# A change to a kernel

A Trainium2 kernel in Tile. Each change is traced through the code before it is run; then its result is given, and at the end why.

## The inputs

From the reference program:

~~~python
D_MODEL = 1024
BATCH = 1
SEQ = 1024
DEPTH = 2
N_EVEN = (DEPTH + 1) // 2
N_ODD = DEPTH // 2
CONV_WIDTH = D_MODEL // 2
CONV_KERNEL = 31
SSM_WIDTH = D_MODEL // 2
SSM_GROUP = 16
SSM_GROUPS = SSM_WIDTH // SSM_GROUP
SSM_STATE = 64
EVEN_IN = 3 * CONV_WIDTH + 2 * SSM_WIDTH
EVEN_MIX = CONV_WIDTH + SSM_WIDTH
ATTN_HEAD_DIM = 128
ATTN_PATTERNS = ((128, 1), (512, 4), (2048, 16))
N_PATTERNS = len(ATTN_PATTERNS)
HEADS_PER_PATTERN = D_MODEL // ATTN_HEAD_DIM
ATTN_QKV = N_PATTERNS * HEADS_PER_PATTERN * ATTN_HEAD_DIM
ATTN_WIDTH = HEADS_PER_PATTERN * ATTN_HEAD_DIM
ODD_IN = 3 * ATTN_QKV + ATTN_WIDTH
ATTN_SCALE = ATTN_HEAD_DIM ** -0.5
ROPE_THETA = 10000.0
EPS = 1e-6
NEG_INF = -1e30
kernel_name = "hybrid_conv_s5_dilated_attn_trunk"
~~~

The reference program's inputs, by name, type and shape:

~~~text
x: float32 [1, 1024, 1024]
c: float32 [1, 1024]
positions: int32 [1, 1024]
mod_w: float32 [2, 1024, 3072]
mod_b: float32 [2, 3072]
norm_w: float32 [2, 1024]
even_w_in: float32 [1, 1024, 2560]
conv_dw_w: float32 [1, 31, 512]
conv_dw_b: float32 [1, 512]
conv_ln_w: float32 [1, 512]
conv_ln_b: float32 [1, 512]
ssm_lam_re: float32 [1, 32, 64]
ssm_lam_im: float32 [1, 32, 64]
ssm_log_dt: float32 [1, 32]
ssm_b_re: float32 [1, 32, 64, 16]
ssm_b_im: float32 [1, 32, 64, 16]
ssm_c_re: float32 [1, 32, 16, 64]
ssm_c_im: float32 [1, 32, 16, 64]
ssm_d: float32 [1, 512]
ssm_glu_w: float32 [1, 512, 512]
ssm_glu_b: float32 [1, 512]
even_w_out: float32 [1, 1024, 1024]
attn_w_in: float32 [1, 1024, 10240]
attn_q_norm_w: float32 [1, 128]
attn_k_norm_w: float32 [1, 128]
attn_w_out: float32 [1, 1024, 1024]
~~~

## The kernel

This version passes the check below. Parts that the changes do not touch are left out, as marked.

~~~python
import math
from contextlib import ExitStack, contextmanager
import numpy as np
import concourse.bass as bass
import concourse.tile as tile
from concourse import mybir
F32 = mybir.dt.float32
F32R = mybir.dt.float32r
I32 = mybir.dt.int32
AF = mybir.ActivationFunctionType
ALU = mybir.AluOpType
AX = mybir.AxisListType
PSUM = bass.MemoryType.PSUM
# ... lines 14 to 19 left out
def _cols():
    if not _COLS:
        o = 0
        for name, n in (("norm_w", 16), ("mod_b", 48), ("conv_b", 4), ("ln_w", 4),
                        ("ln_b", 4), ("glu_b", 4), ("d_skip", 4), ("lam_re", 16), ("lam_im", 16),
                        ("log_dt", 16), ("c_re", 256), ("c_im", 256),
                        ("hsel", 16), ("csel", 8), ("chunk", 128)):
            _COLS[name] = (o, n)
            o += n
        _COLS["_"] = (o, 0)
    return _COLS
# ... lines 31 to 39 left out
def split_parts(v, bits, n):
    out = []
    for i in range(n - 1):
        e = math.floor(math.log2(abs(v)))
        q = 2.0 ** (e - bits + 1)
        p = round(v / q) * q
        out.append(p)
# ... lines 47 to 52 stand in the diff
        self.stop0 = stop0
        self.seq = {}
        nc = self.nc
        self.consts = ctx.enter_context(tc.tile_pool(name="consts", bufs=1))
        self.up = ctx.enter_context(tc.tile_pool(name="up", bufs=1))
        self.dram = ctx.enter_context(tc.tile_pool(name="dram", bufs=1, space=DRAM))
    def u(self, name, dt=F32, shape=None, tag="u"):
        t = self.up.tile([128, 1024], dt, tag=tag, name=name, bufs={"u": 20, "cv": 5, "mw": 1}[tag])
        shape = shape or [128, 1024]
        n = math.prod(shape[1:])
        t = t[:, 0:n]
        if len(shape) == 2:
            return t
        d = {f"a{i}": v for i, v in enumerate(shape[1:])}
        return t.rearrange("p (" + " ".join(d) + ") -> p " + " ".join(d), **d)
    @contextmanager
    def prio(self, base):
        tc = self.tc
        old = tc.cur_priority
        tc.cur_priority = base + self.seq.get(base, 0)
        start = tc.cur_priority
        yield
        self.seq[base] = self.seq.get(base, 0) + tc.cur_priority - start
        tc.cur_priority = old
    def prep(self):
        nc = self.nc
        cols = _cols()
        n = cols["_"][0]
        self.cx0 = self.ctx.enter_context(ExitStack())
        self.c0 = self.cx0.enter_context(self.tc.tile_pool(name="c0", bufs=1))
        self.pk = self.c0.tile([128, n], F32, name="pk")
# ... lines 84 to 87 left out
        self.ident = self.consts.tile([128, 128], F32, name="ident")
        nc.sync.dma_start(self.ident, self.I["ident"])
        self.P = {k: self.pk[:, o:o + m] for k, (o, m) in cols.items() if k != "_"}
        self.cb = self.c0.tile([128, 1024], F32, name="cb")
        with self.prio(-550000):
            nc.sync.dma_start(self.cb[0:1], self.I["c"])
            self.ccol = self.c0.tile([128, 8], F32, name="ccol")
            nc.sync.dma_start(self.ccol, self.I["ccol"])
        self.ones = self.consts.tile([128, 128], F32, name="ones")
# ... lines 97 to 103 stand in the diff
        pos = self.c0.tile([128, 8], I32, name="pos")
        nc.sync.dma_start(pos, self.I["pos"])
        self.posf = self.c0.tile([128, 8], F32, name="posf")
        nc.vector.tensor_copy(self.posf, pos)
        self.bzd = self.dram.tile([4, 128, 1024], F32, name="bzd")
        self.Ud = self.dram.tile([4, 8, 16, 8, 128], F32, name="Ud")
        self.Cd = self.dram.tile([4, 8, 16, 8, 128], F32, name="Cd")
        self.Dd = self.dram.tile([4, 8, 16, 8, 128], F32, name="Dd")
        self.x1d = self.dram.tile([8, 128, 1024], F32, name="x1d")
# ... lines 113 to 119 stand in the diff
        t = lambda s, dt=F32: pool.tile(shape, dt, tag="ex" + s, name=nm + s, bufs=2 if s == "r" else 1)
        yc, n, f, r = t("y"), t("n"), t("f"), t("r")
        v.tensor_scalar(yc, y, 170.0, -170.0, ALU.min, ALU.max)
# ... lines 123 to 154 left out
    def rsqrt_parts(self, pool, ps, w, nm, out, scale=1.0, tag="e"):
# ... lines 156 to 158 left out
        nc.scalar.activation(out, ps, AF.Abs_reciprocal_sqrt, scale=scale, bias=self.eps)
# ... lines 160 to 165 left out
    def rsqrt(self, *a, **k):
        for _ in self.rsqrt_parts(*a, **k):
            pass
        return a[4]
    def split(self, hi, lo, src, heng="scalar", leng="vector"):
# ... lines 171 to 175 left out
        getattr(nc, leng).tensor_tensor(lo, src, hi.bitcast(F32), op=ALU.subtract)
    def affine(self, hi, lo, x, g, rs, sh, eng="vector"):
        nc = self.nc
        nc.vector.scalar_tensor_tensor(x, x, g, rs, ALU.mult, ALU.mult)
        nc.scalar.activation(hi, x, AF.Identity, bias=sh)
        self.rest(lo, x, sh, hi, eng)
# ... lines 182 to 188 left out
    def mm3(self, ps, lh, ll, rh, rl, first, last):
        mm = self.nc.tensor.matmul
        mm(ps, lhsT=lh, rhs=rh, start=first, stop=False)
        mm(ps, lhsT=lh, rhs=rl, start=False, stop=False)
        mm(ps, lhsT=ll, rhs=rh, start=False, stop=last)
# ... lines 194 to 219 stand in the diff
            wp = cx.enter_context(tc.tile_pool(name="w0", bufs=2))
            pp = cx.enter_context(tc.tile_pool(name="ps0", bufs=3, space=PSUM))
            ep = cx.enter_context(tc.tile_pool(name="e0", bufs=4))
# ... lines 223 to 231 stand in the diff
                return ep.tile([128, 512], F32, tag="e", name=name)
            wt = {}
            def load_w(*a):
                with self.prio(-200000):
                    if a[0] not in raws:
                        fetch_w(*a)
                    split_w(a[0])
            raws = {}
            def fetch_w(j, src, kt):
                raws[j] = wp.tile([128, kt, 128], F32, tag="raw", name=f"wr{j}", bufs=3)
                nc.sync.dma_start(raws[j].rearrange("p k n -> p (k n)"), src)
            def split_w(j):
                raw = raws.pop(j)
                hi = wp.tile(list(raw.shape), F32R, tag="wh", name=f"wh{j}")
                lo = wp.tile(list(raw.shape), F32R, tag="wl", name=f"wl{j}")
                self.split(hi, lo, raw)
                wt[j] = (hi, lo)
# ... lines 249 to 257 left out
            with tc.tile_pool(name="start", bufs=8) as sp, order:
# ... lines 259 to 272 left out
                def add(k):
                    for h in range(2):
                        nc.vector.tensor_tensor(sq[k, h], sq[k, h], sq[k + 1, h], op=ALU.add)
# ... lines 276 to 282 stand in the diff
                def split_u(k):
                    if k < 4:
                        hi, lo = (wp.tile([128, 2, 384], F32R, tag=f"w{i}", name=f"wu{i}{k}") for i in "hl")
                    else:
                        hi, lo = (self.u(f"wu{i}{k}", F32R, [128, 2, 384], "mw" if (i, k) == ("l", 6) else "u")
# ... lines 288 to 295 left out
                    for i in range(0 if k else 2):
                        self.split(hi[:, i], lo[:, i], raw[:, i], leng="gpsimd")
                        yield
                def mods(m):
# ... lines 300 to 306 stand in the diff
                        nc.tensor.matmul(sh[:, m % 2, m:m + 1], lhsT=w[:, k], rhs=self.ccol[:, k:k + 1],
# ... lines 308 to 341 left out
                for h in range(2):
                    for k in (6, 7):
                        nc.tensor.matmul(st[h], lhsT=self.ones, rhs=sq[k, h], start=False, stop=(k == 7))
# ... lines 345 to 351 stand in the diff
                    if k == 0:
                        parts = [self.rsqrt_parts(ep, st[h], 512, f"rs{h}", rsb[:, H(h)]) for h in range(2)]
                        mods(8)
                        shift(0)
                        next(parts[0])
                        first = split_u(0)
# ... lines 358 to 380 left out
                    for h in range(2):
                        place(k, h, wu[k], hh[k][:, H(h)], hl[k][:, H(h)])
                for j in (15, 4):
# ... lines 384 to 515 stand in the diff
                else:
# ... lines 517 to 556 stand in the diff
        self.slabs = {}
        with self.prio(-150000):
            for i in range(4):
                raw = self.u(f"fr{i}", shape=[128, 2, 384], tag="cv")
# ... lines 561 to 597 stand in the diff
        x, n = xn[:, 0], xn[:, 1]
        nc.vector.tensor_tensor(x, self.posf.unsqueeze(2).to_broadcast([128, 8, 64]),
                                self.inv.unsqueeze(1).to_broadcast([128, 8, 64]), op=ALU.mult)
        self.reduce_angle(x, n)
        self.sincos(x, n, x, n)
        nc.sync.dma_start(self.rd[0], x)
        nc.sync.dma_start(self.rd[1], n)
    def layer1(self):
        nc, tc, I = self.nc, self.tc, self.I
# ... lines 607 to 609 left out
        with ExitStack() as cx:
            cp = cx.enter_context(tc.tile_pool(name="c1", bufs=1, reuse_waits="tile"))
            w2 = cx.enter_context(tc.tile_pool(name="w2", bufs=2, reuse_waits="tile"))
            rp = cx.enter_context(tc.tile_pool(name="raw1", bufs=3, reuse_waits="tile"))
            qp = cx.enter_context(tc.tile_pool(name="qkv", bufs=3, reuse_waits="tile"))
            ap_ = cx.enter_context(tc.tile_pool(name="att", bufs=2, reuse_waits="tile"))
            pj = cx.enter_context(tc.tile_pool(name="pj", bufs=3, space=PSUM, reuse_waits="tile"))
            pt = cx.enter_context(tc.tile_pool(name="pt", bufs=2, space=PSUM, reuse_waits="tile"))
            psS = cx.enter_context(tc.tile_pool(name="psS", bufs=1, space=PSUM, reuse_waits="tile"))
            psO = cx.enter_context(tc.tile_pool(name="psO", bufs=2, space=PSUM, reuse_waits="tile"))
            pk = cp.tile([128, _cols1()["_"][0]], F32, name="pk1")
# ... lines 621 to 626 left out
            mh = cp.tile([128, 2], F32, name="mh")
# ... lines 628 to 643 left out
            def at(step, order, fn, *a):
                jobs.setdefault(step, []).append((order, len(jobs.get(step, [])), lambda: fn(*a)))
# ... lines 646 to 691 left out
                box["st"] = psS.tile([128, 512], F32, tag="S", name="st")
# ... lines 693 to 704 left out
                    gp.tensor_tensor(x, x, box["rs"], op=ALU.mult)
                else:
                    v.scalar_tensor_tensor(x, x, self.g[1][k], box["rs"], ALU.mult, ALU.mult)
# ... lines 708 to 794 left out
                    st[h] = ap_.tile([128, 32], F32, tag="st", name=f"st{h}")
# ... lines 796 to 805 left out
                ps = psS.tile([128, 128 * len(ks)], F32, tag="S", name="S")
# ... lines 807 to 820 left out
                E = ap_.tile([128, 512], F32, tag="E", name="E")
# ... lines 822 to 834 left out
            def ptrans2(h, kind, t):
                w = 128 * len(unit(kind, t))
                PT = ap_.tile([128, 512], F32, tag="PT", name="PT")
# ... lines 838 to 842 left out
            def pv1(h, kind, t):
                key, i, n = okey(h, kind, t)
                PT = box.pop(("P", h, kind, t))
# ... lines 846 to 870 left out
            def merge2(h):
                sT = ap_.tile([32, 128], F32, tag="sT", name="sT", bufs=1)
                v.tensor_copy(sT, box.pop(("st", h)))
                sd = self.sd[h]
                nc.sync.dma_start(sd, sT)
                R = ap_.tile([8, 4, 128], F32, tag="R", name="R", bufs=1)
# ... lines 877 to 884 left out
                M = ap_.tile([8, 128], F32, tag="M", name="M", bufs=1)
# ... lines 886 to 919 left out
                th = ap_.tile([128, 512], F32, tag="E", name="th")
# ... lines 921 to 993 left out
                    op[n] = pool.tile([128, 512], F32, tag=tag, name="po")
# ... lines 995 to 997 left out
            def fetch_x(n):
                m, b = units[n]
                xr[n] = ap_.tile([128, 512], F32, tag=("E", "PT")[n % 2], name="xr")
                nc.sync.dma_start(xr[n], self.x1d[m][:, b * 512:b * 512 + 512])
# ... lines 1002 to 1045 left out
        nc, P, cp = self.nc, self.P, self.c0
# ... lines 1047 to 1063 left out
        nc, P, cp, t16 = self.nc, self.P, self.c0, self.t16
# ... lines 1065 to 1067 left out
        pr, pi = cp.tile([128, 9, 16], F32, name="pr"), cp.tile([128, 9, 16], F32, name="pi")
        self.pr, self.pi = pr, pi
# ... lines 1070 to 1097 left out
        lr, li, ar, ai = P["lam_re"], P["lam_im"], pr[:, 1], pi[:, 1]
        v.tensor_tensor(den, lr, lr, op=ALU.mult)
# ... lines 1100 to 1108 left out
        v.tensor_tensor(kr, nr, lr, op=ALU.mult)
# ... lines 1110 to 1116 left out
        v.tensor_tensor(ki, ai, lr, op=ALU.mult)
# ... lines 1118 to 1139 left out
        self.quarter = cp.tile([128, 1], F32, name="quarter")
        nc.gpsimd.memset(self.quarter, TURN / 4)
        yield
    def ssm_params(self):
        nc, P = self.nc, self.P
        cp = self.c0
        gp = nc.gpsimd
        pr, pi, kr, ki = self.pr, self.pi, self.kr, self.ki
# ... lines 1148 to 1151 left out
        sh = [128, 16, 16]
# ... lines 1153 to 1171 left out
        self.bbd = [cp.tile([128, 4, 2, 32], F32, name=f"bbd{i}") for i in range(1)]
        for i in range(1):
# ... lines 1174 to 1181 stand in the diff
            for j in range(3):
                mm(p[j, h], lhsT=w[0][:, f[j]], rhs=hi, start=(k == 0), stop=False)
            for j in range(3):
                mm(p[j, h], lhsT=w[1][:, f[j]], rhs=hi, start=False, stop=False)
            for j in range(3):
                mm(p[j, h], lhsT=w[0][:, f[j]], rhs=lo, start=False, stop=(k == 7))
        return p, place
    def ssm_u(self, j, p):
        nc = self.nc
        ut = self.S(f"ut{j}", shape=[128, 8, 128], tag="cv")
        for h in range(2):
            nc.scalar.activation(ut[:, :, h * 64:(h + 1) * 64], p[j, h].rearrange("p (c t) -> p t c", t=8),
                                 AF.Copy)
        nc.sync.dma_start(self.Ud[j].rearrange("g h t c -> (g h) t c"), ut)
# ... lines 1196 to 1202 stand in the diff
        gp, v = nc.gpsimd, nc.vector
        qs = slice(4 * j, 4 * j + 4)
        T = L(f"T{j}", "T", [128, 2, 4, 128], 2)
        n = L(f"TS{j}", "t2", [128, 4, 128], 3)
        sh = [128, 4, 128]
# ... lines 1208 to 1214 left out
        nc.scalar.activation(y, y, AF.Sin, scale=-TURN, bias=self.quarter)
        sh = [128, 4, 8, 16]
# ... lines 1217 to 1233 left out
        pk = ps(f"pk{j}", [128, 128])
        for q in range(4):
            for i in range(2):
                nc.tensor.matmul(pk[32 * q:32 * q + 32], lhsT=bd[:, q, i],
                                 rhs=HC[:, i, q].rearrange("p t h -> p (t h)"), start=(i == 0), stop=(i == 1),
                                 tile_position=(0, 32 * q))
# ... lines 1240 to 1243 left out
        nc.sync.dma_start(self.Kd[j], kp)
        M = L(f"M{j}", "M", [128, 8, 128])
# ... lines 1246 to 1251 stand in the diff
        tg = L(f"GS{j}", "t2", sh, 3)
        br = self.bbr[:, qs].unsqueeze(3).to_broadcast(sh)
        bi = self.bbi[:, qs].unsqueeze(3).to_broadcast(sh)
# ... lines 1255 to 1262 left out
        for i in range(2):
            pg = ps(f"pgt{j}{i}")
            for q in range(4):
# ... lines 1266 to 1271 stand in the diff
            for i, s in enumerate((sr, si)):
                nc.tensor.matmul(s[o:o + 64, q * 128:(q + 1) * 128], lhsT=GT[:, i, q, o:o + 64], rhs=U[:, g],
# ... lines 1274 to 1281 left out
        v.tensor_tensor(W[:, 1], r4(sr), s, op=ALU.mult)
# ... lines 1283 to 1291 stand in the diff
        V, W, c, s = V[:, :, :, 0:127], W[:, :, :, 0:127], c[:, :, 0:127], s[:, :, 0:127]
        v.tensor_tensor(xs[:, 0], W[:, 0], c, op=ALU.mult)
        v.tensor_tensor(V[:, 0], W[:, 1], s, op=ALU.mult)
        v.tensor_tensor(xs[:, 1], W[:, 0], s, op=ALU.mult)
# ... lines 1296 to 1301 stand in the diff
            d = [py[b][:, q * 128:(q + 1) * 128] for b in range(2)]
            for b in range(2):
                nc.tensor.matmul(d[b], lhsT=M[:, 2 * q + b], rhs=U[:, 2 * q + b], start=True, stop=False)
# ... lines 1305 to 1309 left out
        for b in range(2):
            nc.scalar.activation(Y[:, b::2], py[b].rearrange("p (g c) -> p g c", g=4), AF.Copy)
        for t in range(8):
            nc.sync.dma_start(self.Yd[j][:, :, t].rearrange("g h c -> h g c"), Y[16 * t:16 * t + 16])
# ... lines 1314 to 1319 stand in the diff
    tok = p // 512 * 512 + p // 32 % 4 * 128 + p % 32 * 4 + p // 128 % 4
    n = np.arange(128)
    return tok, n % 32 * 4 + n // 32
def lay_out(inp):
# ... lines 1324 to 1329 left out
    pk = np.zeros((128, n), f)
# ... lines 1331 to 1368 left out
    d = {
# ... lines 1370 to 1377 left out
        "pack": pk,
# ... lines 1379 to 1385 stand in the diff
        "wo0": tl(a["even_w_out"][0]).reshape(8, 128, 1024),
        "wqkv": qkv.reshape(8, 3, 128, 8, 384),
# ... lines 1388 to 1409 left out
~~~

## The check

Each version is built for the chip and then run in the instruction-level simulator with its race detector on. The run must end, and the outputs must be finite and agree with the reference within bounds. A version can fail by a data race, a semaphore race, a deadlock, NaN or inf, wrong values, a read of memory that it has not written, or a refusal by the build. The simulator fills memory that was never written with NaN and refuses most reads of bytes that still belong to an earlier tile. Tile gives a tile its slot at its first write; tiles of one tag take their slots in the order in which the code first writes them, while other ready work may be reordered; a deadlock over slots is found when the kernel is built.

## Change 1, to the kernel above

~~~diff
--- before.py
+++ after.py
@@ -47,6 +47,7 @@
         v -= p
     out.append(float(np.float32(v)))
     return out
+MODR = ((0, 16), (0, 20), (1, 8), (1, 12), (1, 0), (1, 4), (1, 16), (1, 20))
 class Trunk:
     def __init__(self, ctx, tc, I, out, stop0=False):
         self.ctx, self.tc, self.nc, self.I, self.out = ctx, tc, tc.nc, I, out
@@ -97,7 +98,7 @@
         nc.vector.memset(self.ones, 1.0 / 1024.0)
         self.eps = self.consts.tile([128, 1], F32, name="eps")
         nc.vector.memset(self.eps, EPS)
-        self.mod = [[self.consts.tile([128, 1], F32, name=f"mod{i}_{m}") for m in range(24)] for i in range(2)]
+        self.mod = [[self.consts.tile([128, 1], F32, name=f"mod0_{m}") for m in range(16)] + [None] * 8, [None] * 24]
         self.rd = self.dram.tile([2, 128, 8, 64], F32, name="rd")
         self.inv = self.c0.tile([128, 64], F32, name="inv")
         nc.sync.dma_start(self.inv, self.I["inv"])
@@ -113,7 +114,9 @@
         self.od = self.dram.tile([8, 128, 1024], F32, name="od")
         self.sd = self.dram.tile([8, 32, 128], F32, name="sd")
         self.ad = self.dram.tile([8, 2, 8, 128], F32, name="ad")
-        self.g = [[self.consts.tile([128, 1], F32, name=f"g{i}_{m}") for m in range(8)] for i in range(2)]
+        self.g1 = self.consts.tile([128, 8], F32, name="g1")
+        self.g = [[self.consts.tile([128, 1], F32, name=f"g0_{m}") for m in range(8)],
+                  [self.g1[:, m:m + 1] for m in range(8)]]
     def exp_acc(self, pool, y, shape, nm):
         nc = self.nc
         v = nc.vector
@@ -194,26 +197,46 @@
     def dot_c(self, out, w, c):
         self.nc.vector.tensor_tensor_reduce(out=w, in0=w, in1=self.cb[:, c], scale=1.0, scalar=0.0, op0=ALU.mult,
                                             op1=ALU.add, accum_out=out)
-    def mod_scale(self, layer, m):
+    def mod_scale(self, m):
         if 8 <= m < 16:
+            nw = _cols()["norm_w"][0] + m - 8
+            self.nc.vector.scalar_tensor_tensor(self.g[0][m - 8], self.mod[0][m], 1.0, self.pk[:, nw:nw + 1],
+                                                ALU.add, ALU.mult)
+    def mod_bias(self, layer, m, n=1):
+        o = _cols()["mod_b"][0] + layer * 24 + m
+        return self.pk[:, o:o + n]
+    def mod_rows(self, ps, pr):
+        nc = self.nc
+        w = self.u("mw", tag="mw").rearrange("p (i m n) -> p i m n", i=2, m=4)
+        crep = self.cb[:, 0:256].rearrange("p (k n) -> p k n", k=8)
+        rows = self.cb[:, 256:384]
+        p = pr("pr")[:, 0:128]
+        for n, (layer, m) in enumerate(MODR):
+            for q in range(4):
+                for i in range(2):
+                    nc.sync.dma_start(w[:, i], self.I["mod_r"][n, 2 * q + i])
+                yield
+                for i in range(2):
+                    k = 2 * q + i
+                    for j in range(4):
+                        nc.tensor.matmul(p[32 * j:32 * j + 32], lhsT=crep[:, k], rhs=w[:, i, j], start=(k == 0),
+                                         stop=(k == 7), tile_position=(0, 32 * j))
+            nc.scalar.activation(rows, p, AF.Copy)
+            self.mod_late = (ps, rows, layer, m)
+    def mod_turn(self):
+        if self.mod_late is None:
+            return
+        ps, rows, layer, m = self.mod_late
+        self.mod_late = None
+        nc = self.nc
+        c = ps(f"mc{layer}{m}")[:, 0:4]
+        nc.tensor.matmul(c, lhsT=rows, rhs=self.ident[:, 0::32], start=True, stop=True)
+        t = self.consts.tile([128, 4], F32, name=f"mod{layer}_{m}")
+        nc.vector.tensor_tensor(t, c, self.mod_bias(layer, m, 4), op=ALU.add)
+        self.mod[layer][m:m + 4] = [t[:, j:j + 1] for j in range(4)]
+        if layer and 8 <= m < 16:
             nw = _cols()["norm_w"][0] + layer * 8 + m - 8
-            self.nc.vector.scalar_tensor_tensor(self.g[layer][m - 8], self.mod[layer][m], 1.0, self.pk[:, nw:nw + 1],
-                                                ALU.add, ALU.mult)
-    def mod_bias(self, layer, m):
-        o = _cols()["mod_b"][0] + layer * 24 + m
-        return self.pk[:, o:o + 1]
-    def mod_cols(self, cols):
-        nc = self.nc
-        w = self.u("mw", tag="mw")
-        for layer, m in cols:
-            h = self.c0.tile([128, 2], F32, tag="mh", name="mh", bufs=2)
-            for i in range(2):
-                c = slice(512 * i, 512 * i + 512)
-                nc.sync.dma_start(w[:, c], self.I["mod_w"][layer, m][:, c])
-                self.dot_c(h[:, i:i + 1], w[:, c], c)
-            nc.vector.scalar_tensor_tensor(self.mod[layer][m], h[:, 0:1], h[:, 1:2], self.mod_bias(layer, m),
-                                           ALU.add, ALU.add)
-            self.mod_scale(layer, m)
+            nc.vector.scalar_tensor_tensor(self.g1[:, m - 8:m - 4], t, 1.0, self.pk[:, nw:nw + 4], ALU.add, ALU.mult)
     def layer0(self):
         nc, tc, I = self.nc, self.tc, self.I
         with self.cx0 as cx:
@@ -223,9 +246,11 @@
             self.wp, self.pp, self.ep = wp, pp, ep
             S = self.S = self.u
             def ps(name, shape=None, tag="ps"):
-                return pp.tile(shape or [128, 512], F32, tag=tag, name=name)
+                return pp.tile(shape or [128, 512], F32, tag=tag, name=name, bufs={"ps": 3, "pm": 2}[tag])
             def pm(name, shape=None):
                 return ps(name, shape, "pm")
+            def pr(name):
+                return pp.tile([128, 512], F32, tag="pr", name=name, bufs=1)
             def pc(name):
                 return pp.tile([128, 2, 512], F32, tag="pc", name=name, bufs=1)
             def E(name):
@@ -276,7 +301,7 @@
                         nc.tensor.matmul(st[h], lhsT=self.ones, rhs=sq[k, h], start=(k == 0), stop=False)
                 def fetch_m(m):
                     mw[m] = sp.tile([128, 1024], F32, tag="m", name=f"mw0_{m}")
-                    nc.sync.dma_start(mw[m], I["mod_w"][0, m] if m > 7 else I["shift0"][m])
+                    nc.sync.dma_start(mw[m], I["scale0"][m - 8] if m > 7 else I["shift0"][m])
                 def fetch_u(k):
                     raws["u", k] = sp.tile([128, 2, 384], F32, tag="m", name=f"wur{k}")
                     nc.sync.dma_start(raws["u", k].rearrange("p a b -> p (a b)"), I["wu"][k // 2])
@@ -300,7 +325,7 @@
                     c = self.mod[0][m]
                     self.dot_c(c, mw[m], slice(0, 1024))
                     nc.vector.tensor_tensor(c, c, self.mod_bias(0, m), op=ALU.add)
-                    self.mod_scale(0, m)
+                    self.mod_scale(m)
                 def shift(m):
                     w = mw[m].rearrange("p (k n) -> p k n", k=8)
                     for k in range(8):
@@ -345,7 +370,7 @@
                 rsb = sp.tile([128, 1024], F32, name="rsb", bufs=1)
                 self.csel = self.c0.tile([128, 8], F32, name="csel")
                 sh = pc("sh")
-                pu, place = self.ssm_u_psum(ps, pm)
+                pu, place = self.ssm_u_psum(ps, pm, pr)
                 for k in range(8):
                     hh.append(self.u(f"h0h{k}", F32R))
                     hl.append(self.u(f"h0l{k}", F32R))
@@ -384,132 +409,205 @@
                     split_w(j)
                 nc.vector.tensor_copy(self.csel, self.P["csel"])
             self.ssm_params()
-            def proj(j, evac):
-                if j not in wt:
-                    load_w(j, I["w0"][j], 8)
-                hi, lo = wt.pop(j)
-                for h in range(2):
-                    p = ps(f"pj{j}_{h}")
-                    s = slice(h * 512, (h + 1) * 512)
-                    for k in range(8):
-                        self.mm3(p, hi[:, k], lo[:, k], hh[k][:, s], hl[k][:, s], k == 0, k == 7)
-                    evac(h, p)
+            nc.vector.tensor_copy(self.cb[:, 0:256].rearrange("p (k n) -> p k n", k=8),
+                                  self.ccol.unsqueeze(2).to_broadcast([128, 8, 32]))
+            cx.enter_context(tc.manual_schedule(engines={mybir.EngineType.DVE, mybir.EngineType.Activation,
+                                                         mybir.EngineType.PE}))
+            seq = [15]
+            for j in range(4):
+                seq += [4 + j, j]
+            seq += [16, 17, 18, 19, "g0", "g1", "g2", "g3", 8, 9, 10, 11]
+            seq += [f"o{m}b" for m in range(5)] + [f"o{m}a" for m in range(5)]
+            seq += [f"o{m}" for m in range(5, 8)] + [f"p{m}" for m in range(8)]
+            def source(key):
+                if isinstance(key, int):
+                    return I["w0"][key], 8
+                m = int(key[1])
+                if key[0] == "g":
+                    return I["glu_w"][m], 4
+                w = I["wo0"][m]
+                return (w, 8) if len(key) == 2 else ((w[:, 0:512], 4) if key[2] == "a" else (w[:, 512:1024], 4))
+            fetched = [3]
+            def begin(i):
+                if i + 1 < len(seq) and seq[i + 1] not in wt:
+                    split_w(seq[i + 1])
+                while fetched[0] < min(i + 5, len(seq)):
+                    with self.prio(-200000):
+                        fetch_w(seq[fetched[0]], *source(seq[fetched[0]]))
+                    fetched[0] += 1
             sx = cx.enter_context(ExitStack())
             self.sp = sx.enter_context(tc.tile_pool(name="ssm", bufs=1))
-            ysg = [None] * 4
-            us = [self.ssm_u(j, pu) for j in range(3)]
-            last = {}
-            proj(15, lambda h, p: last.update({(3, h): p}))
-            us.append(self.ssm_u(3, last))
-            for j in range(4):
-                self.ssm_quarter(j, us[j], pm, ysg)
-            cut = lambda a, b: a.rearrange("p (t c) -> p t c", t=8)[:, :, b * 64:b * 64 + 64]
+            ysg, acc, us = [None] * 4, [None] * 4, [None] * 4
+            for j in range(3):
+                us[j] = self.ssm_u(j, pu)
+            cutb = lambda a, b: a.rearrange("p (t c) -> p t c", t=8)[:, :, b * 64:b * 64 + 64]
             late = lambda a: a.rearrange("p (c t) -> p t c", t=8)
             short = lambda a: a.rearrange("p (t c) -> p t c", t=8)
-            acc = []
+            mods = [None]
+            self.mod_late = None
+            def mod_step():
+                if mods[0] is None:
+                    mods[0] = self.mod_rows(ps, pr)
+                next(mods[0], None)
+            side = {}
+            def at(t, fn, *a):
+                side.setdefault(t, []).append(lambda: fn(*a))
+            quarter = [self.ssm_quarter(j, us, pm, ysg) for j in range(4)]
+            conv = [None] * 4
+            at(1, self.rope_tables)
             for j in range(4):
-                sg = [None, None]
-                at = S(f"at{j}", tag="cv")
-                def ev_gate(h, p):
-                    sg[h] = E(f"sg{j}_{h}")
-                    nc.scalar.activation(short(sg[h]), late(p), AF.Sigmoid)
-                def ev_a(h, p):
-                    nc.vector.tensor_tensor(cut(at, h), late(p), short(sg[h]), op=ALU.mult)
-                proj(4 + j, ev_gate)
-                proj(j, ev_a)
-                acc.append(self.conv(j, at, pc))
-            def ev_bz(h, p):
-                t = E("z")
-                nc.scalar.activation(short(t), late(p), AF.Silu)
-                nc.sync.dma_start(self.bzd[j][:, h * 512:(h + 1) * 512], t)
-            for j in range(4):
-                proj(16 + j, ev_bz)
-            with self.prio(400000):
-                self.mod_cols([(0, m) for m in range(16, 24)] + [(1, m) for m in range(24)])
-                self.rope_tables()
-            sx.close()
-            ga = cx.enter_context(tc.tile_pool(name="gluA", bufs=4))
-            gx = cx.enter_context(ExitStack())
-            gb = gx.enter_context(tc.tile_pool(name="gluB", bufs=4))
-            zp = gx.enter_context(tc.tile_pool(name="z", bufs=4))
+                for t in (2, 3, 5, 6, 7, 7, 8, 11):
+                    at(4 * j + t, next, quarter[j], None)
+                for t in (8, 9, 10, 12):
+                    at(4 * j + t, lambda j: next(conv[j], None), j)
+            ga = gb = gx = zp = None
+            ysh, ysl = [], []
+            def glu_pools():
+                nonlocal ga, gb, gx, zp
+                sx.close()
+                ga = cx.enter_context(tc.tile_pool(name="gluA", bufs=4))
+                gx = cx.enter_context(ExitStack())
+                gb = gx.enter_context(tc.tile_pool(name="gluB", bufs=4))
+                zp = gx.enter_context(tc.tile_pool(name="z", bufs=4))
             Z = lambda: zp.tile([128, 512], F32, tag="z", name="z")
-            ysh, ysl = [], []
-            for j in range(4):
+            def split_s(j):
                 a, b = (p.tile([128, 1024], F32R, tag="g", name=f"ys{j}") for p in (ga, gb))
                 self.split(a, b, ysg[j])
                 ysh.append(a)
                 ysl.append(b)
-            for m in range(4):
-                load_w(f"g{m}", I["glu_w"][m], 4)
-                hi, lo = wt.pop(f"g{m}")
-                for h in range(2):
-                    p = ps(f"pg{m}_{h}")
-                    s = slice(h * 512, (h + 1) * 512)
-                    for k in range(4):
-                        self.mm3(p, hi[:, k], lo[:, k], ysh[k][:, s], ysl[k][:, s], k == 0, k == 3)
-                    t = E(f"gs{m}_{h}")
-                    nc.scalar.activation(t, p, AF.Sigmoid, bias=self.P["glu_b"][:, m:m + 1])
-                    nc.vector.tensor_tensor(ysg[m][:, s], ysg[m][:, s], t, op=ALU.mult)
+            at(21, glu_pools)
+            for j, t in enumerate((21, 22, 23, 24)):
+                at(t, split_s, j)
+            ln = [{}, {}]
+            def ln_sum(b):
+                q = ln[b]["q"] = wp.tile([128, 512], F32, tag="cm", name=f"ls{b}")
+                for j in range(1, 4):
+                    nc.gpsimd.tensor_tensor(short(q), cutb(acc[j], b), short(q) if j > 1 else cutb(acc[0], b), op=ALU.add)
+            def ln_mean(b):
+                ln[b]["mu"] = pm(f"mu{b}")
+                nc.tensor.matmul(ln[b]["mu"], lhsT=self.ones, rhs=ln[b]["q"], start=True, stop=True)
+            def ln_center(b, i):
+                mu = ln[b]["mu"]
+                q = []
+                for j in (2 * i, 2 * i + 1):
+                    x = cutb(acc[j], b)
+                    nc.vector.scalar_tensor_tensor(x, short(mu), -2.0, x, ALU.mult, ALU.add)
+                    q.append(E(f"lq{b}{j}"))
+                    nc.scalar.activation(short(q[-1]), x, AF.Square)
+                nc.vector.tensor_tensor(q[1], q[1], q[0], op=ALU.add)
+                ln[b][i] = q[1]
+            def ln_var(b):
+                ln[b]["va"] = pm(f"va{b}")
+                for i in range(2):
+                    nc.tensor.matmul(ln[b]["va"], lhsT=self.ones, rhs=ln[b][i], start=(i == 0), stop=(i == 1))
+            def ln_rsqrt(b):
+                ln[b]["y"] = self.rsqrt(ep, ln[b]["va"], 512, f"lr{b}", E(f"lr{b}"), 2.0)
+            def ln_norm(b, js):
+                for j in js:
+                    x = cutb(acc[j], b)
+                    nc.vector.tensor_tensor(x, x, short(ln[b]["y"]), op=ALU.mult)
+                    nc.scalar.activation(x, x, AF.Silu, scale=self.P["ln_w"][:, j:j + 1],
+                                         bias=self.P["ln_b"][:, j:j + 1])
+            for b in range(2):
+                at(25, ln_sum, b)
+                t = 27 + 4 * b
+                at(t, ln_mean, b)
+                at(t, ln_center, b, 0)
+                at(t + 1, ln_center, b, 1)
+                at(t + 2, ln_var, b)
+                at(t + 2, ln_rsqrt, b)
+                at(t + 3, ln_norm, b, (0, 1, 2, 3))
             yc = [[None, None] for _ in range(8)]
             def split_y(n, y, b):
                 for i in range(2):
                     f = lambda a: a.rearrange("p (r q s i) -> p i r q s", r=4, q=4, s=16)[:, i]
                     self.split(f(yc[n][b][:, 0]), f(yc[n][b][:, 1]),
                                y.rearrange("p (i r b q s) -> p i b r q s", i=2, r=4, b=2, q=4)[:, i, b])
-            for j in range(4):
-                for b in range(2):
-                    yc[4 + j][b] = (gb, ga)[b].tile([128, 2, 512], F32R, tag="g", name=f"yc{4 + j}_{b}")
+            zs = {}
+            def load_z(j, b):
+                zs[j, b] = Z()
+                nc.sync.dma_start(zs[j, b], self.bzd[j][:, b * 512:b * 512 + 512])
+            def out_s(j, b):
+                yc[4 + j][b] = (gb, ga)[b].tile([128, 2, 512], F32R, tag="g", name=f"yc{4 + j}_{b}")
+                y = cutb(ysg[j], b)
+                nc.vector.tensor_tensor(y, y, short(zs.pop((j, b))), op=ALU.mult)
+                split_y(4 + j, ysg[j], b)
+            def out_a(j, b):
+                yc[j][b] = self.u(f"yc{j}_{b}", F32R, [128, 2, 512])
+                split_y(j, acc[j], b)
+            for n in range(8):
+                b, j = divmod(n, 4)
+                at(33 + n, load_z, j, b)
+                at(34 + n, out_s, j, b)
+                at(42 + n, out_a, j, b)
+            sg, last = {}, {}
+            at_ = {}
+            def evac(key, h, p):
+                if key == 15:
+                    last[3, h] = p
+                    if h:
+                        us[3] = self.ssm_u(3, last)
+                elif key in (4, 5, 6, 7):
+                    sg[h] = E(f"sg{h}")
+                    nc.scalar.activation(short(sg[h]), late(p), AF.Sigmoid)
+                elif key in (0, 1, 2, 3):
+                    if h == 0:
+                        at_[key] = S(f"at{key}", tag="cv")
+                    nc.vector.tensor_tensor(cutb(at_[key], h), late(p), short(sg[h]), op=ALU.mult)
+                    if h:
+                        conv[key] = self.conv(key, at_[key], pc, acc)
+                        next(conv[key])
+                elif key in (16, 17, 18, 19):
+                    t = E("z")
+                    nc.scalar.activation(short(t), late(p), AF.Silu)
+                    nc.sync.dma_start(self.bzd[key - 16][:, h * 512:(h + 1) * 512], t)
+                elif key in (8, 9, 10, 11):
                     z = Z()
-                    nc.sync.dma_start(z, self.bzd[j][:, b * 512:b * 512 + 512])
-                    y = cut(ysg[j], b)
-                    nc.vector.tensor_tensor(y, y, short(z), op=ALU.mult)
-                    split_y(4 + j, ysg[j], b)
-            for b in range(2):
-                mu = pm(f"mu{b}")
-                q = wp.tile([128, 512], F32, tag="cm", name=f"ls{b}")
-                for j in range(1, 4):
-                    nc.gpsimd.tensor_tensor(short(q), cut(acc[j], b), short(q) if j > 1 else cut(acc[0], b), op=ALU.add)
-                nc.tensor.matmul(mu, lhsT=self.ones, rhs=q, start=True, stop=True)
-                va = pm(f"va{b}")
-                for j in range(4):
-                    x = cut(acc[j], b)
-                    nc.vector.scalar_tensor_tensor(x, short(mu), -2.0, x, ALU.mult, ALU.add)
-                    if j % 2 == 0:
-                        q2 = E(f"lq{b}{j}")
-                        nc.scalar.activation(short(q2), x, AF.Square)
-                        continue
-                    q = E(f"lq{b}{j}")
-                    nc.scalar.activation(short(q), x, AF.Square)
-                    nc.vector.tensor_tensor(q, q, q2, op=ALU.add)
-                    nc.tensor.matmul(va, lhsT=self.ones, rhs=q, start=(j == 1), stop=(j == 3))
-                y = self.rsqrt(ep, va, 512, f"lr{b}", E(f"lr{b}"), 2.0)
-                for j in range(4):
-                    x = cut(acc[j], b)
-                    nc.vector.tensor_tensor(x, x, short(y), op=ALU.mult)
-                    nc.scalar.activation(x, x, AF.Silu, scale=self.P["ln_w"][:, j:j + 1],
-                                         bias=self.P["ln_b"][:, j:j + 1])
-            def ev_az(h, p):
-                z = Z()
-                nc.scalar.activation(short(z), late(p), AF.Silu)
-                nc.vector.tensor_tensor(cut(acc[j], h), cut(acc[j], h), short(z), op=ALU.mult)
-            for j in range(4):
-                proj(8 + j, ev_az)
-            for b in range(2):
-                for j in range(4):
-                    yc[j][b] = self.u(f"yc{j}_{b}", F32R, [128, 2, 512])
-                    split_y(j, acc[j], b)
+                    nc.scalar.activation(short(z), late(p), AF.Silu)
+                    x = cutb(acc[key - 8], h)
+                    nc.vector.tensor_tensor(x, x, short(z), op=ALU.mult)
+                else:
+                    m, s = int(key[1]), slice(h * 512, (h + 1) * 512)
+                    t = E(f"gs{m}_{h}")
+                    nc.scalar.activation(t, p, AF.Sigmoid, bias=self.P["glu_b"][:, m:m + 1])
+                    nc.vector.tensor_tensor(ysg[m][:, s], ysg[m][:, s], t, op=ALU.mult)
+            done = None
+            for t in range(42):
+                i, h = divmod(t, 2)
+                key = seq[i]
+                if done:
+                    evac(*done)
+                if h == 0:
+                    begin(i)
+                for fn in side.pop(t, ()):
+                    fn()
+                self.mod_turn()
+                if 4 <= t < 26 or t in (27, 31) or t > 33:
+                    mod_step()
+                p = ps(f"p{key}_{h}")
+                hi, lo = wt[key]
+                s = slice(h * 512, (h + 1) * 512)
+                glu = key in ("g0", "g1", "g2", "g3")
+                rh, rl = (ysh, ysl) if glu else (hh, hl)
+                n = len(rh)
+                for k in range(n):
+                    self.mm3(p, hi[:, k], lo[:, k], rh[k][:, s], rl[k][:, s], k == 0, k == n - 1)
+                done = (key, h, p)
+            evac(*done)
+            mod_step()
             self.h1 = [[None, None] for _ in range(8)]
             self.x1 = [None] * 4
-            def out_mm(p, m, b, hi, lo, ks, first, last):
-                for i, k in enumerate(ks):
-                    self.mm3(p, hi[:, i], lo[:, i], yc[k][b][:, 0], yc[k][b][:, 1], first and i == 0,
-                             last and i == len(ks) - 1)
-            def residual(p, m, b, xr):
-                x, out = self.x1, self.out if self.stop0 else self.x1d
+            xr = {}
+            def fetch_x(m, b):
+                with self.prio(-100000):
+                    xr[m, b] = self.u(f"xr{m}_{b}", shape=[128, 512], tag="cv")
+                    nc.sync.dma_start(xr[m, b], I["xp"][m][:, b * 512:b * 512 + 512])
+            def residual(p, m, b):
+                x = self.x1
                 if m % 2 == 0:
                     x[m // 2] = S(f"x1_{m}_{b}", shape=[128, 2, 512])
                 x = x[m // 2][:, m % 2]
-                nc.vector.scalar_tensor_tensor(x, p, self.mod[0][16 + m], xr, ALU.mult, ALU.add)
+                nc.vector.scalar_tensor_tensor(x, p, self.mod[0][16 + m], xr.pop((m, b)), ALU.mult, ALU.add)
                 if m == 0:
                     self.q1 = self.u(f"xq{b}", shape=[128, 512], tag="cv")
                     nc.scalar.activation(self.q1, x, AF.Square)
@@ -517,40 +615,49 @@
                     q = E(f"xq{m}{b}")
                     nc.scalar.activation(q, x, AF.Square)
                     nc.vector.tensor_tensor(self.q1, self.q1, q, op=ALU.add)
-                nc.sync.dma_start(out[m][:, b * 512:b * 512 + 512], x)
-            for b in range(2):
-                if b == 1:
-                    gx.close()
-                    self.first_slabs()
-                xr, po = [], {}
-                for m in range(8):
-                    with self.prio(-100000):
-                        xr.append(self.u(f"xr{m}_{b}", shape=[128, 512], tag="cv"))
-                        nc.sync.dma_start(xr[m], I["xp"][m][:, b * 512:b * 512 + 512])
-                    if b == 0 and m < 5:
-                        po[m] = (ps if m < 3 else pm)(f"po{m}_{b}")
-                        load_w(f"o{m}b", I["wo0"][m][:, 512:1024], 4)
-                        out_mm(po[m], m, b, *wt.pop(f"o{m}b"), range(4, 8), True, False)
-                        if m < 4:
-                            continue
-                        for m in range(5):
-                            load_w(f"o{m}a", I["wo0"][m][:, 0:512], 4)
-                            out_mm(po[m], m, b, *wt.pop(f"o{m}a"), range(4), False, True)
-                            residual(po[m], m, b, xr[m])
-                        continue
-                    load_w(f"o{m}", I["wo0"][m], 8)
-                    p = (ps if m % 2 else pm)(f"po{m}_{b}")
-                    out_mm(p, m, b, *wt.pop(f"o{m}"), range(8), True, True)
-                    residual(p, m, b, xr[m])
-                if b == 0 or self.stop0:
-                    st = pc("st1")[:, 0]
-                    nc.tensor.matmul(st, lhsT=self.ones, rhs=self.q1, start=True, stop=True)
-                    rs = self.u(f"rs1{b}", shape=[128, 512], tag="cv")
-                    self.rsqrt(ep, st, 512, f"rs1{b}", rs)
-                    for k in range(8):
-                        h = self.h1[k][b] = self.u(f"h1_{k}_{b}", F32R, [128, 2, 512])
-                        self.affine(h[:, 0], h[:, 1], self.x1[k // 2][:, k % 2], self.g[1][k], rs, self.mod[1][k],
-                                    ("vector", "gpsimd")[k % 2])
+                nc.sync.dma_start(self.x1d[m][:, b * 512:b * 512 + 512], x)
+            st = {}
+            def stat():
+                p = pc("st1")[:, 0]
+                nc.tensor.matmul(p, lhsT=self.ones, rhs=self.q1, start=True, stop=True)
+                st["r"] = self.u("rs10", shape=[128, 512], tag="cv")
+                self.rsqrt(ep, p, 512, "rs10", st["r"])
+            def hidden(k):
+                h = self.h1[k][0] = self.u(f"h1_{k}_0", F32R, [128, 2, 512])
+                self.affine(h[:, 0], h[:, 1], self.x1[k // 2][:, k % 2], self.g[1][k], st["r"], self.mod[1][k],
+                            ("vector", "gpsimd")[k % 2])
+            def open_slabs():
+                gx.close()
+                self.first_slabs()
+            at(56, stat)
+            for k in range(8):
+                at(57 + k // 2, hidden, k)
+            at(58, open_slabs)
+            done, po = None, {}
+            for i in range(21, len(seq)):
+                t, key = i + 21, seq[i]
+                m, b = int(key[1]), int(key[0] == "p")
+                if done:
+                    residual(*done)
+                    done = None
+                begin(i)
+                for fn in side.pop(t, ()):
+                    fn()
+                self.mod_turn()
+                whole = len(key) == 2
+                if whole or key[2] == "b":
+                    po[m] = (ps if (m % 2 if whole else m < 3) else pm)(f"po{key}")
+                if whole or key[2] == "a":
+                    fetch_x(m, b)
+                ks = range(8) if whole else (range(4) if key[2] == "a" else range(4, 8))
+                hi, lo = wt[key]
+                for n, k in enumerate(ks):
+                    self.mm3(po[m], hi[:, n], lo[:, n], yc[k][b][:, 0], yc[k][b][:, 1],
+                             n == 0 and (whole or key[2] == "b"), n == len(ks) - 1 and (whole or key[2] == "a"))
+                if whole or key[2] == "a":
+                    done = (po[m], m, b)
+            residual(*done)
+            assert not side, side.keys()
     def first_slabs(self):
         nc = self.nc
         self.w1 = self.ctx.enter_context(self.tc.tile_pool(name="w1", bufs=4, side="right", reuse_waits="tile"))
@@ -561,37 +668,50 @@
                 nc.sync.dma_start(raw, self.I["wqkv"][0, 0, :, 2 * i:2 * i + 2])
                 self.slabs[0, i] = tuple(self.w1.tile([128, 2, 384], F32R, tag=t, name=t) for t in ("wh", "wl"))
                 self.split(*self.slabs[0, i], raw, leng="gpsimd")
-    def conv(self, j, at, pc):
+    def conv(self, j, at, pc, acc):
         nc = self.nc
         taps = self.wp.tile([128, 8, 5, 8], F32, tag="taps", name=f"taps{j}", bufs=1)
         nc.sync.dma_start(taps.rearrange("p g d t -> p g (d t)"), self.I["taps"][j])
         nc.sync.dma_start(self.Cd[j].rearrange("g h t c -> (g h) (t c)"), at)
         U = self.u(f"Uc{j}", shape=[128, 8, 128], tag="cv")
         nc.sync.dma_start(U, self.Cd[j].rearrange("g h t c -> (h t) g c"))
-        p = pc(f"pc{j}").rearrange("p i (g c) -> p i g c", g=4)
-        Y = self.u(f"Yc{j}", shape=[128, 2, 4, 128], tag="cv")
+        yield
         sh = [128, 10, 8, 8]
         sel = self.csel.unsqueeze(1).unsqueeze(3).to_broadcast(sh)
         tp = taps.rearrange("p g d t -> p (g d) t")
-        for n in range(4):
-            M = self.wp.tile(sh, F32, tag="cm", name=f"cm{j}{n}")
-            nc.vector.tensor_tensor(M, sel, tp[:, 10 * n:10 * n + 10].unsqueeze(2).to_broadcast(sh), op=ALU.mult)
+        M = []
+        def weights(n):
+            M.append(self.wp.tile(sh, F32, tag="cm", name=f"cm{j}{n}"))
+            nc.vector.tensor_tensor(M[n], sel, tp[:, 10 * n:10 * n + 10].unsqueeze(2).to_broadcast(sh), op=ALU.mult)
+        def products(n):
             for d in range(5):
                 for o in range(2):
                     for i in range(2):
                         r, c = slice(64 * i, 64 * i + 64), slice(64 * o, 64 * o + 64)
-                        nc.tensor.matmul(p[c, i, n, d:128], lhsT=M[r, 5 * o + d].rearrange("p h t -> p (h t)"),
+                        nc.tensor.matmul(p[c, i, n, d:128], lhsT=M[n][r, 5 * o + d].rearrange("p h t -> p (h t)"),
                                          rhs=U[r, 2 * n + o, 0:128 - d], start=(d == 0), stop=(d == 4),
                                          tile_position=(64 * i, 64 * o))
+        weights(0)
+        weights(1)
+        yield
+        p = pc(f"pc{j}").rearrange("p i (g c) -> p i g c", g=4)
+        products(0)
+        products(1)
+        weights(2)
+        weights(3)
+        yield
+        products(2)
+        products(3)
+        Y = self.u(f"Yc{j}", shape=[128, 2, 4, 128], tag="cv")
         for i in range(2):
             nc.scalar.activation(Y[:, i], p[:, i], AF.Copy)
             for o in range(2):
                 nc.sync.dma_start(self.Dd[j].rearrange("(n o) (i h) t c -> i o (h t) n c", o=2, i=2)[i, o],
                                   Y[64 * o:64 * o + 64, i])
-        a = self.u(f"cv{j}", tag="cv")
+        a = acc[j] = self.u(f"cv{j}", tag="cv")
         nc.sync.dma_start(a, self.Dd[j].rearrange("g h t c -> (g h) (t c)"))
+        yield
         nc.vector.tensor_scalar(a, a, self.P["conv_b"][:, j:j + 1], None, ALU.add)
-        return a
     def rope_tables(self):
         nc = self.nc
         xn = self.u("ro", shape=[128, 2, 8, 64], tag="mw")
@@ -1174,8 +1294,8 @@
             gp.memset(self.bbd[i], 0.0)
         self.Yd = self.dram.tile([4, 8, 16, 8, 128], F32, name="Yd")
         self.Kd = self.dram.tile([4, 128, 240], F32, name="Kd")
-    def ssm_u_psum(self, ps, pm):
-        p = {(j, h): (ps if 2 * j + h < 3 else pm)(f"pu{j}_{h}") for j in range(3) for h in range(2)}
+    def ssm_u_psum(self, ps, pm, pr):
+        p = {(j, h): (ps, ps, ps, pm, pm, pr)[2 * j + h](f"pu{j}_{h}") for j in range(3) for h in range(2)}
         mm = self.nc.tensor.matmul
         def place(k, h, w, hi, lo):
             f = [slice(j * 128, j * 128 + 128) for j in range(3)]
@@ -1196,7 +1316,7 @@
         U = self.S(f"U{j}", shape=[128, 8, 128])
         nc.sync.dma_start(U, self.Ud[j].rearrange("g h t c -> (h t) g c"))
         return U
-    def ssm_quarter(self, j, U, ps, ysg):
+    def ssm_quarter(self, j, us, ps, ysg):
         nc, S = self.nc, self.S
         def L(name, tag, shape, bufs=1):
             return self.sp.tile(shape, F32, tag=tag, name=name, bufs=bufs)
@@ -1246,6 +1366,7 @@
         kd = self.Kd[j].rearrange("(g h) x -> h g x", h=16)
         for t in range(8):
             nc.sync.dma_start(M[t::8], kd[:, :, (7 - t) * 16:(7 - t) * 16 + 128])
+        yield
         sh = [128, 4, 16, 8]
         GT = L(f"GT{j}", "GT", [128, 2, 4, 128])
         G = [L(f"G{j}{i}", "t2", sh, 3) for i in range(2)]
@@ -1266,6 +1387,8 @@
                 nc.tensor.transpose(pg[:, q * 128:(q + 1) * 128], G[i][:, q].rearrange("p h t -> p (h t)"),
                                     self.ident)
             nc.scalar.activation(GT[:, i], pg.rearrange("p (q n) -> p q n", q=4), AF.Copy)
+        yield
+        U = us[j]
         sr, si = ps(f"sr{j}"), ps(f"si{j}")
         for g in range(8):
             q, o = g // 2, 64 * (g % 2)
@@ -1283,9 +1406,11 @@
         v.tensor_tensor(V[:, 0], V[:, 0], W[:, 0], op=ALU.add)
         v.tensor_tensor(V[:, 1], V[:, 1], W[:, 1], op=ALU.subtract)
         for i in range(2):
+            yield
             for q in range(4):
                 v.tensor_tensor_scan(W[:, i, q], self.m8[:, 4 * j + q:4 * j + q + 1].to_broadcast([128, 128]),
                                      V[:, i, q], 0.0, ALU.mult, ALU.add)
+        yield
         X = L(f"X{j}", "X", [128, 2, 4, 128])
         gp.memset(X[:, :, :, 0:1], 0.0)
         xs = X[:, :, :, 1:128]
@@ -1296,6 +1421,7 @@
         v.tensor_tensor(V[:, 1], W[:, 1], c, op=ALU.mult)
         v.tensor_tensor(xs[:, 0], xs[:, 0], V[:, 0], op=ALU.subtract)
         v.tensor_tensor(xs[:, 1], xs[:, 1], V[:, 1], op=ALU.add)
+        yield
         Y = L(f"Y{j}", "VW", [128, 8, 128], 2)
         py = [ps(f"py{j}{b}") for b in range(2)]
         for q in range(4):
@@ -1314,6 +1440,7 @@
         yt = S(f"yt{j}", shape=[128, 8, 128])
         nc.sync.dma_start(yt, self.Yd[j].rearrange("g h t c -> (g h) t c"))
         ysg[j] = yt.rearrange("p t c -> p (t c)")
+        yield
         nc.scalar.activation(ysg[j], ysg[j], AF.Gelu)
 def p_order():
     p = np.arange(1024)
@@ -1379,7 +1506,8 @@
         "b": np.concatenate([pair(a["ssm_b_re"][0]), pair(a["ssm_b_im"][0])], 1),
         "pack1": pk1,
         "ident": np.eye(128, dtype=f),
-        "mod_w": a["mod_w"].transpose(0, 2, 1).reshape(2, 24, 128, 1024),
+        "scale0": a["mod_w"][0].T.reshape(24, 128, 1024)[8:16],
+        "mod_r": np.stack([a["mod_w"][i][:, 128 * m:128 * m + 512].reshape(8, 128, 512) for i, m in MODR]),
         "w0": tl(a["even_w_in"][0]).reshape(20, 128, 1024),
         "wu": a["even_w_in"][0][:, 1536:1920].reshape(4, 2, 128, 384).transpose(0, 2, 1, 3).reshape(4, 128, 768),
         "glu_w": tl(a["ssm_glu_w"][0]).reshape(4, 128, 512),
~~~

### Trace

1. The diff, hunk by hunk.
   - `MODR`: eight (layer, m) groups of four columns.
   - `self.mod`, `self.g`, `self.g1`: late modulation columns become [128,4] tiles with views, and `g1` is [128,8].
   - `mod_rows`, `mod_turn`: replace `mod_cols` and use tag `mw`, `cb[:, 0:384]`, a `pr` bank and a `ps` bank.
   - PSUM: `ps` 3, `pm` 2, `pr` 1, `pc` one two-bank tile.
   - Start phase: reads `scale0`, and `ssm_u_psum` takes `pr`.
   - Main body: a manual schedule for DVE, ACT and PE, the list `seq`, a `side` table keyed by step t, deferred `evac` and `residual`.
   - `conv` and `ssm_quarter` become generators (tags `cv`, `cm`, `taps`, `ssm` pool).
   - `lay_out`: `scale0` and `mod_r` replace `mod_w`.

2. PSUM banks: 3 + 2 + 1 + 2 = 8, the eight the Trainium skill's PSUM page gives. The six `pu` tiles take `(ps, ps, ps, pm, pm, pr)`, which matches the slots 3, 2, 1. Closed.

3. Do the `mod_rows` matmuls disturb each other? Output `p[32*j:32*j+32]` is quadrant j and lhsT is [128,32]. The PSUM page says a first matmul clears its bank only in the quadrants it writes, so four groups in one bank are independent. `rows` then holds column group j in partitions 32j to 32j+31, and `self.ident[:, 0::32]` picks row 32j, giving out[n, j]. The weights are 1024 rows reshaped to (8,128,512), so k indexes blocks of 128 rows. Closed for the visible layout; the packing line of `ccol` is left out.

4. Count of `mod_step`. Eight groups of four yields make 32, and the last matmuls need a 33rd call. Calls: t=4..25 is 22, plus 27 and 31 is 24, plus 34..41 is 32, plus the one after the loop is 33. The last `mod_late` is taken by `mod_turn` at t=42, whose `ps` tile is read by DVE before `po` tiles need the bank. Closed.

5. Indices of `seq`: 15 is 0; the four pairs are 1..8; 16..19 are 9..12; g0..g3 are 13..16; 8..11 are 17..20; `o0b`..`o4b` are 21..25; `o0a`..`o4a` are 26..30; `o5`..`o7` are 31..33; `p0`..`p7` are 34..41. Weight slots: at i the split of i+1 needs the tile of i-1, whose matmuls are earlier in PE order. Raw slots: at i=0 entries 2, 3, 4 are outstanding, three slots, provided entry 2 was fetched earlier. That fetch is in left-out lines.

6. Do the quarter pieces outlive `sx.close()`? Quarter 3 steps at 14, 15, 17, 18, 19, 19, 20, 23. The seventh piece (t=20) is the last to use `self.sp`; the close is at t=21. The eighth is Gelu at 23, and `split_s(3)` is at 24. `M` has one slot and M(j+1) is requested at 4j+6 before M(j) is read at 4j+8, but its writer is a sync DMA, which the manual engines do not hold. Other `ssm` tags are left out.

7. Tag `cv`, five slots. At t=18 the holders are cv0, cv1, Uc2, at3, Uc3. Yc2 needs a release: the PE products of conv 2 come just before and release Uc2, and at3 goes once stored. At t=22 cv0..cv2 and Uc3 leave one for Yc3. `fetch_x` first runs at t=47, after `out_a` at 46 has ended acc0. No cycle.

8. The output phase uses t = i + 21, so `o7` runs at t=54, `p0` at 55, `p1` at 56, `p2` at 57, `p3` at 58. Each iteration first runs
   `if done: residual(*done)`
   and only later `for fn in side.pop(t, ()): fn()`. So residual(o7) runs at 55 and residual(p0) at 56.

9. Does `stat` at t=56 see half 0's sum? Residual(p0) at 56 has m=0, b=1 and executes `self.q1 = self.u(f"xq{b}", ...)` before the side list. `stat` then multiplies `self.ones` by the new `self.q1`, holding squares of only m=0 of half 1. The norm for half 0 is taken from one eighth of the channels of the other half. This is a real fault, finite on its own.

10. What does `hidden(k)` read? It uses `self.x1[k // 2][:, k % 2]` when called. `residual` rebinds the same list: `x[m // 2] = S(f"x1_{m}_{b}", shape=[128, 2, 512])` for even m.
    - t=57: residual(p1) has written `x1_0_1[:, 1]`. `hidden(0)` and `hidden(1)` read the b=1 tile, both halves written, wrong data.
    - t=58: residual(p2) makes `x1_2_1` and writes only `[:, 0]`. Then `hidden(2)` reads `[:, 0]` and `hidden(3)` reads `[:, 1]`.

11. Who writes `x1_2_1[:, 1]` before that? Its only writer is the residual with m=3, b=1. `p3` is issued at t=58 and its residual runs at the start of t=59. `hidden(3)` is called at t=58 by `at(57 + k // 2, hidden, k)`, as 57 + 1 = 58. In `affine` the first instruction is `scalar_tensor_tensor(x, x, g, rs, ...)` on DVE, which reads those 512 floats per partition. No dependency can bring a later program write forward to it, and DVE is in manual order.

12. What do the bytes hold? Tag `u` has 20 slots, and the 16 `hh`/`hl` tiles plus others have used them already, so the right half of `x1_2_1` still carries an earlier tile's bytes. That read is refused by the simulator.

13. Does the pattern go on? At t=59 residual(p3) writes into x1[1], and `hidden(4)`, `hidden(5)` still find `x1_4_0`. At t=60 residual(p4) rebinds x1[2] only, and `hidden(6)`, `hidden(7)` read x1[3] of half 0. Only k=0..3 take the wrong tile, and only k=3 an unwritten half.

14. Could the build fail before? Live `u` tiles near the end: 4 yc, 4 + 4 x1, 8 h1, at most 20. `side` keys end at 60 and t ends at 62, so `assert not side` holds. No cycle follows from printed lines; hidden `ssm` tags and the early fetch of entry 2 leave some doubt.

15. Weighing: the read in step 11 is certain on every schedule and comes during the run, before outputs could be compared, so it outranks the wrong statistic of step 9 and the wrong tile of step 10. The forecast is a refused read of bytes that `x1_2_1` never wrote; wrong values or NaN would follow if it were let through.

Verdict before the run: it reads memory that it has not written, or goes out of bounds (chance of passing: 4 in 100).

### Result

The version read memory that it had not written, or went out of bounds.

~~~text
RuntimeError: Attempt to read data for sbuf tensor x1_2_1_4049 (id: 497) accessed memory that's potentially conflicting with
  - h0h5_633 (line 61, 
~~~

## Trying a fix

Step 11 already found this fault, and steps 9 and 10 name its companions. Tensor `x1_2_1_4049` (id 497) is that step's tile; `h0h5_633`, from line 61, is the earlier owner of the bytes. The message is cut there. `stat` and `hidden` must run before the tiles are rebound.

~~~diff
--- before.py
+++ after.py
@@ -630,7 +630,7 @@
                 gx.close()
                 self.first_slabs()
-            at(56, stat)
+            at(55, stat)
             for k in range(8):
-                at(57 + k // 2, hidden, k)
+                at(55 + k // 2, hidden, k)
             at(58, open_slabs)
             done, po = None, {}
~~~

At 55 `stat` follows residual(o7) and precedes residual(p0). The `hidden` pairs run at 55 to 58, while `x1` is rebound at 56, 58, 60 and 62, always after its pair. Four `yc`, eight `x1` and eight `h1` tiles fill at most 20 `u` slots. `rs10` ends before `open_slabs` at 58, leaving `xq1` and four slabs for five `cv` slots. The remaining risk is wrong values from the new modulation layout, which the refused read hid. Chance of passing: 85 in 100.

The patched version passed the check.

The pass confirms that half 0's statistic and `hidden` now read half-0 data, and the build found no deadlock over the slots; the patched version was not run on a chip. This cures the fault. The try's "must run before the tiles are rebound" is too strong: callbacks that kept references to half 0's `self.q1` tile and to its four `x1` tiles would also read half-0 data.

## Why change 1 failed

The checker's rule decides it: most reads of bytes that still belong to an earlier tile are refused, this `scalar_tensor_tensor` on DVE included. The second fault falls under plain program order: a callback reads whatever `self.q1` or `self.x1` names when it is called. In the kernel before the change, the statistic and all eight `affine` calls of half 0 stood in the `b == 0` block, ahead of any half-1 `residual`.

A chip would be harmed too, by the code: channel block 3 would take stale bytes, and blocks 0 to 2 would take half-1 tiles (not run).

The trace in hindsight. Steps 8, 9, 10 and 11 decided it and hold, and step 12's earlier tile is confirmed by the message. Recounted: 33 `mod_step` calls, p2 issued at t=57, p3's `residual` at t=59, last side key 60, last t 62. In the patched version the last side key is 58. The second fault, in step 9, was real by the code, though the refused read ended the run before any value was compared. The run settles the doubt of step 14: the build found no slot cycle. Steps 3, 5 and 6 leaned in part on left-out lines, for `ccol`, the early fetch and the other `ssm` tags; the later pass is consistent with them.

To carry over. When a block is split into deferred callbacks in a software-pipelined loop, list for each callback the step at which it reads a rebindable attribute or list entry, and compare it with the step at which the next half's code rebinds that entry and writes each part of the new tile.
